# A change to a kernel

A Trainium2 kernel in raw Bass. Each change is traced through the code before it is run; then its result is given, and at the end why.

## The inputs

From the reference program:

~~~python
D_MODEL = 1024
BATCH = 1
SEQ = 1024
DEPTH = 2
DEC_BATCH = 8
DEC_SEQ = 16
PAST_LEN = 256
CHUNK = 64
QBLOCK = 128
N_GROUPS = 4
GROUP_W = D_MODEL // N_GROUPS
MIX_W = N_GROUPS * GROUP_W
EPS = 1e-6
MLA_H = 4
MLA_DN = 64
MLA_DR = 32
MLA_DV = GROUP_W // MLA_H
MLA_R = 128
ROPE_THETA = 10000.0
DIFF_H = 4
DIFF_DH = GROUP_W // (2 * DIFF_H)
SGU_H = 4
SGU_CHUNK = 128
SGU_DC = GROUP_W // SGU_H
GDN_H = 4
GDN_DK = GROUP_W // GDN_H
GDN_DV = GROUP_W // GDN_H
GDN_CONV = 4
GDN_CHUNK = 64
D_FF = 2816
FFN_CONV = 3
T5_BUCKETS = 32
T5_MAX_DIST = 128
IN_COLS = (MLA_H * (MLA_DN + MLA_DR), MLA_R, MLA_DR,
           2 * DIFF_H * DIFF_DH, 2 * DIFF_H * DIFF_DH, 2 * DIFF_H * DIFF_DH,
           GROUP_W, GROUP_W,
           3 * GROUP_W, GROUP_W, GDN_H, GDN_H)
D_IN = sum(IN_COLS)
kernel_name = 'hybrid_streaming_encoder_step'
~~~

The reference program's inputs, by name, type and shape:

~~~text
x_prompt: float32 [1, 1024, 1024]
x_sample: float32 [8, 16, 1024]
cache_mla_latent: float32 [2, 8, 256, 128]
cache_mla_krope: float32 [2, 8, 256, 32]
cache_diff_k: float32 [2, 8, 256, 4, 2, 32]
cache_diff_v: float32 [2, 8, 256, 4, 64]
state_gdn_conv: float32 [2, 8, 3, 768]
state_gdn_s: float32 [2, 8, 4, 64, 64]
state_ffn_conv: float32 [2, 8, 2, 5632]
t5_table: float32 [32, 4]
final_g: float32 [1024]
norm1_g: float32 [2, 1024]
w_in: float32 [2, 1024, 2856]
mla_lat_g: float32 [2, 128]
mla_w_uk: float32 [2, 128, 4, 64]
mla_w_uv: float32 [2, 128, 4, 64]
diff_lam_q1: float32 [2, 32]
diff_lam_k1: float32 [2, 32]
diff_lam_q2: float32 [2, 32]
diff_lam_k2: float32 [2, 32]
diff_sub_g: float32 [2, 64]
sgu_ln_g: float32 [2, 256]
sgu_ln_b: float32 [2, 256]
sgu_w: float32 [2, 4, 128, 128]
sgu_b: float32 [2, 4, 128]
gdn_conv_w: float32 [2, 4, 768]
gdn_a_log: float32 [2, 4]
gdn_dt_bias: float32 [2, 4]
gdn_norm_g: float32 [2, 64]
w_out: float32 [2, 1024, 1024]
norm2_g: float32 [2, 1024]
ffn_w_up: float32 [2, 1024, 5632]
ffn_conv_w: float32 [2, 3, 5632]
ffn_w_down: float32 [2, 2816, 1024]
~~~

## The kernel

This version passes the check below. Parts that the changes do not touch are left out, as marked.

~~~python
from contextlib import ExitStack, contextmanager
import concourse.bass as bass
from concourse import mybir
F32 = mybir.dt.float32
F32R = mybir.dt.float32r
ALU = mybir.AluOpType
ACT = mybir.ActivationFunctionType
AX_X = mybir.AxisListType.X
P = 128
DEPTH = 2
D_MODEL, SEQ, DEC_BATCH, DEC_SEQ, PAST = 1024, 1024, 8, 16, 256
SAMPLE = DEC_BATCH * DEC_SEQ
# ... lines 13 to 16 left out
NB, BLK = 3, TOK // 3
# ... lines 18 to 20 left out
FF_TILES = D_FF // P
# ... lines 22 to 27 left out
MLA_TILES, DIFF_TILES, SGU_TILES, GDN_TILES = 6, 4, 2, 8
# ... lines 29 to 38 left out
CC = {}
_n = 0
for _name, _w in (("ident", P), ("head_put", 32), ("flip", P), ("flip16", P), ("upto", P),
                  ("tri64", P), ("tri16", P), ("blk64", P), ("blk16", P), ("neg64", P), ("neg16", P),
                  ("hc_of_row", 4), ("row_c0", 1), ("row_c1", 1), ("batch_of_row", DEC_BATCH), ("comb", 64)):
    CC[_name] = (_n, _n + _w)
    _n += _w
CCOLS = _n
# ... lines 47 to 64 left out
JOIN_TILES = GDN_TILES + 2
DIFF_ORDER = (2, 3, 0, 1)
ROW = TOK * 4
def ffn_tiles():
    parts = FF_TILES // 2
    tiles, ups = [], 0
    for q in range(parts + 1):
        downs = [("down", q - 1, 2 * q - 2), ("down", q - 1, 2 * q - 1)] if q >= 1 else []
        for i in range(4 if q < parts else 0):
            if i == 3 and q < parts - 1:
                tiles += downs
            tiles.append(("up", ups, (i % 2) * FF_TILES + 2 * q + i // 2))
            ups += 1
        if q >= parts - 1:
            tiles += downs
    return tiles, ups
def build(nc, d):
    top = ExitStack()
    with top:
# ... lines 84 to 87 left out
        def at(name, shape, byte, dtype=F32):
# ... lines 89 to 99 left out
        ones = at("ones", [P, P], 1280)
# ... lines 101 to 104 left out
        cst = at("cst", [P, CCOLS], 2592)
# ... lines 106 to 148 left out
        s_col = at("s_col", [P, PT_TILES, HEADS], R(35, 2176))
        PS = top.enter_context(nc.psum_tensor("PS", [P, 8, 512], F32))
        keep_names = ("w_in0", "w_in1", "w_hi", "w_lo", "x_moved", "kept_out", "out_done", "y_moved", "split_kept0", "split_kept1", "states_out")
        lsem = [top.enter_context(nc.semaphore(n)) for n in keep_names]
        w_loaded, (w_hid, w_lod, x_moved, kept_out, out_done, y_moved, kept0, kept1, states_out) = lsem[0:2], lsem[2:]
        def C(name):
            return cst[:, CC[name][0]:CC[name][1]]
# ... lines 156 to 163 stand in the diff
            for lo in starts:
                hi = lo
                while hi + 1 in nums:
                    hi += 1
                nc.gpsimd.sem_clear(range(lo, hi + 1))
            nc.all_engine_barrier(sem_only=True)
        @contextmanager
        def stage(*names):
            with ExitStack() as st:
                sems = [st.enter_context(nc.semaphore(n)) for n in names]
# ... lines 174 to 252 left out
        def bank(n, b, r=P):
            return PS[0:r, (n * NB + b) % 6, 0:BLK]
        def sgu_stage(l):
# ... lines 256 to 263 left out
            with stage("sgu_par", "prod_ready", "freed_a", "sv_ready", "sv_freed", "vn_ready", "mix_ready", "mix_done",
                       "sgu_out", "sgu_link", "w_masked", "var_recip", "var_root", "sp_arg", "sp_exp", "qn_in") as (block, sems):
                spar, ready, fa, svr, svf, vnr, mr, md, so, lnk, wm, vrc, vrt, sarg, sexp, qnin = sems
# ... lines 267 to 280 left out
                def _(pe):
                    token_products(pe, SV_AT, 264, svr, svf)
                    products(pe, SU_AT, SGU_TILES, ready, {"A": fa}, own)
                    pe.wait_ge(wm, 1)
                    pe.wait_ge(fa, SGU_TILES * NB)
                    for t in range(TT):
                        pe.wait_ge(vnr, t + 1)
                        if t >= 2:
                            pe.wait_ge(md, t - 1)
                        for hh in range(HEADS):
                            r = 64 * (hh % 2)
                            mm = pe.matmul(PS[r:r + 64, t % 2, (hh // 2) * P:(hh // 2 + 1) * P],
# ... lines 293 to 298 stand in the diff
                        w_low(pool, n)
                @block.scalar
                def _(act):
                    w_high(act, SU_AT)
                    act.wait_ge(svr, TT)
                    w_high(act, SU_AT + 1)
                    w_high(act, MLA_W)
                    act.wait_ge(vrc, 1)
                    act.sqrt(bn[:, :, 7], bn[:, :, 7]).then_inc(vrt, 1)
                    for n in range(SGU_TILES):
                        for b in range(NB):
                            act.wait_ge(ready, n * NB + b + 1)
                            act.copy(suT[:, n, b * BLK:(b + 1) * BLK], bank(n, b)).then_inc(fa, 1)
# ... lines 312 to 320 left out
                def _(dve):
                    link = Link(dve, lnk)
                    dve.wait_ge(spar, 48)
                    for e, mask in enumerate(("upto", "tri16")):
                        link(dve.tensor_tensor(wsT[:, e], wsT[:, e], C(mask).unsqueeze(1).to_broadcast([P, HEADS, P]),
# ... lines 326 to 346 left out
                    dve.wait_ge(fa, SGU_TILES * NB)
# ... lines 348 to 363 left out
        def mla_stage(l):
# ... lines 365 to 371 left out
            with stage("mla_aux", "prod_ready", "freed_a", "freed_v", "lat_sq_ready", "lat_sum", "lat_ready", "kr_ready",
                       "mla_link", "kv_out", "lat_recip", "lat_root") as (block, sems):
                (aux, ready, fa, fv, lsq, lsum, lready, krready, lnk, kvout, lrc, lrt) = sems
                freed = {"A": fa, "V": fv}
                @block.sync
                def _(sp):
# ... lines 378 to 387 left out
                    sp.wait_ge(lready, NB)
# ... lines 389 to 392 left out
                def lat_sums(pe, blocks):
                    for b in blocks:
                        pe.wait_ge(lsq, b + 1)
                        if b == 2:
                            pe.wait_ge(lready, 1)
                        pe.matmul(PS[:, 6 + b % 2, 0:BLK], ones[:, :], sq[:, b, :], start=True,
                                  stop=True).then_inc(lsum, 1)
                @block.tensor
                def _(pe):
                    for n in range(MLA_LATE):
# ... lines 403 to 409 left out
                                pe.wait_ge(freed[who], sum(own(v // NB) == who for v in range(u - 5)))
                            for k in range(KD):
                                mm = split_product(pe, PS[:, u % 6, 0:BLK], ws[:, slot, 0, k * P:(k + 1) * P],
                                                   ws[:, slot, 1, k * P:(k + 1) * P], h2[:, 0, k, cols],
                                                   h2[:, 1, k, cols], k == 0, k == KD - 1)
                            mm.then_inc(ready, 1)
                        if n == KR:
# ... lines 417 to 422 stand in the diff
                        w_low(pool, n)
                @block.scalar
                def _(act):
                    def split(n):
                        if n >= 1:
                            act.wait_ge(ready, NB * n)
                        w_high(act, MLA_W + n + 2)
                    split(0)
                    for b in range(NB):
                        act.wait_ge(ready, LAT * NB + b + 1)
                        act.activation(sq[:, b, :], bank(LAT, b), ACT.Square).then_inc(lsq, 1)
                        act.copy(latT[:, b * BLK:(b + 1) * BLK], bank(LAT, b)).then_inc(fa, 1)
# ... lines 435 to 442 left out
                def _(dve):
# ... lines 444 to 446 left out
                    for b in range(NB):
                        cols = slice(b * BLK, (b + 1) * BLK)
                        dve.wait_ge(ready, KR * NB + b + 1)
                        dve.tensor_tensor(tk[0:32, :], bank(KR, b)[0:32], cosT[0:32, cols], ALU.mult)
                        link(dve.tensor_tensor(tk[32:64, :], bank(KR, b)[32:64], sinT[32:64, cols], ALU.mult))
                        link(dve.tensor_copy(bank(KR, b)[0:32], tk[32:64, :]))
                        link(dve.tensor_tensor(krT[64:96, cols], tk[0:32, :], bank(KR, b)[0:32], ALU.add))
                        dve.sem_inc(fv, 1)
                        dve.sem_inc(krready, 1)
                    for b in range(NB):
                        cols = slice(b * BLK, (b + 1) * BLK)
                        dve.wait_ge(lsum, b + 1)
                        dve.wait_ge(fa, b + 1)
# ... lines 460 to 463 left out
                        dve.scalar_tensor_tensor(out=latT[:, cols], in0=latT[:, cols], scalar=G("lat_g"),
                                                 in1=s, op0=ALU.mult, op1=ALU.mult).then_inc(lready, 1)
                    for b in range(NB):
                        dve.wait_ge(ready, QR * NB + b + 1)
                        dve.scalar_tensor_tensor(out=t1[:, b, :], in0=bank(QR, b), scalar=scale,
                                                 in1=cosT[:, b * BLK:(b + 1) * BLK], op0=ALU.mult,
                                                 op1=ALU.mult).then_inc(fv, 1)
                    for b in range(NB):
                        dve.wait_ge(ready, QS * NB + b + 1)
                        link(dve.scalar_tensor_tensor(out=bank(QS, b), in0=bank(QS, b), scalar=scale,
                                                      in1=sinT[:, b * BLK:(b + 1) * BLK], op0=ALU.mult,
                                                      op1=ALU.mult))
                        for hh in range(HEADS):
                            ins = dve.tensor_tensor(qT[64:96, hh, b * BLK:(b + 1) * BLK],
                                                    t1[32 * hh:32 * hh + 32, b, :],
                                                    bank(QS, b)[32 * hh:32 * hh + 32], ALU.add)
# ... lines 480 to 498 left out
        def diff_stage(l, bias_p):
# ... lines 500 to 502 left out
            order += [(n, b) for n in range(2, DIFF_TILES) for b in range(NB)]
            place = {nb: i for i, nb in enumerate(order)}
            with stage("prod_ready", "freed_a", "dv_ready", "dv_freed", "lam_link", "lam_exp", "lam_dot", "bias_in",
# ... lines 506 to 508 left out
                    block, (ready, fa, dvr, dvf, lnk, lexp, ldot, bin_, high, split, hf, hh,
# ... lines 510 to 519 left out
                def _(sp):
                    sp.dma_start(x_keep[:, 2:4, :], x[:, 2:4, :]).then_inc(xa, 16)
                    sp.dma_start(par[:, :], d["par"][l]).then_inc(cin, 16)
                    sp.dma_start(cst[:, :], d["consts"]).then_inc(cin, 16)
# ... lines 524 to 531 left out
                    for n in range(DIFF_TILES):
# ... lines 533 to 535 left out
                        if n == 1:
                            sp.wait_ge(fa, 2 * NB)
                            sp.dma_start(d["o_dk"][l], dkT[:, :, :]).then_inc(out_done, 16)
                    w_load(sp, l, GDN_W + 2)
                    sp.wait_ge(out_done, 16)
                    sp.wait_ge(dvf, TT)
                    sp.dma_start(d["o_dv"][l], dv[:, :, :]).then_inc(out_done, 16)
                    sp.wait_ge(bin_, 16)
                    sp.wait_ge(cin, 32)
# ... lines 545 to 550 stand in the diff
                        if u == 0:
                            pe.wait_ge(flo, 1)
                        if u >= 6:
                            pe.wait_ge(fa, u - 5)
                        cols = slice(b * BLK, (b + 1) * BLK)
                        slot = (DQK_W + n) % SSLOTS
                        for k in range(KD):
                            if n == 0:
                                pe.wait_ge((hld, hlp)[k % 2], b * KD // 2 + k // 2 + 1)
                            mm = split_product(pe, PS[:, u % 6, 0:BLK], ws[:, slot, 0, k * P:(k + 1) * P],
                                               ws[:, slot, 1, k * P:(k + 1) * P], h2[:, 0, k, cols], h2[:, 1, k, cols],
# ... lines 562 to 567 stand in the diff
                        for k in range(1, KD, 2):
                            low(pool, b, k).then_inc(hlp, 1)
                    pool.wait_ge(w_hid, 1)
                    pool.tensor_tensor(ws[:, 0, 1, HALF_W:2 * HALF_W], wf[:, 0, HALF_W:2 * HALF_W],
                                       ws[:, 0, 0, HALF_W:2 * HALF_W].bitcast(F32), ALU.subtract).then_inc(w_lod, 1)
                    lows(0)
                    w_low(pool, DQK_W + 1)
# ... lines 575 to 579 left out
                def _(act):
# ... lines 581 to 595 left out
                    for u, (n, b) in enumerate(order):
# ... lines 597 to 600 left out
                        act.mul(dst, PS[:, u % 6, 0:BLK], 1.0 if n < 2 else 32 ** -0.5).then_inc(fa, 1)
# ... lines 602 to 607 left out
                def _(dve):
# ... lines 609 to 635 left out
                    def lambdas():
# ... lines 637 to 639 left out
                        link(dve.tensor_tensor(lam[:, 46:47], lam[:, 45:46], C("row_c1"), ALU.mult))
                        link(dve.tensor_tensor(lam[:, 47:48], lam[:, 46:47], C("row_c0"), ALU.add))
                    for n in range(DIFF_TILES):
# ... lines 643 to 645 left out
                        for b in range(NB):
                            cols = slice(b * BLK, (b + 1) * BLK)
                            dve.wait_ge(fa, place[n, b] + 1)
# ... lines 649 to 659 left out
        def expand_stage(kT, val, lat_s):
            with stage("wide_ready", "wide_freed", "turned") as (block, (wready, wfreed, tready)):
                @block.tensor
                def _(pe):
                    for pr in range(2):
                        for c in range(2):
                            pe.matmul(PS[:, 2 * pr + c, :], wuk[:, pr * P:(pr + 1) * P],
                                      latT[:, 512 * c:512 * c + 512], start=True, stop=True).then_inc(wready, 1)
                    for t in range(PT_TILES):
                        if t >= 4 and t % 2 == 0:
                            pe.wait_ge(wfreed, t // 2 - 1)
# ... lines 671 to 676 stand in the diff
                        for c in range(2):
                            act.wait_ge(wready, 2 * pr + c + 1)
                            for e in range(2):
                                act.copy(kT[0:64, 2 * pr + e, 512 * c:512 * c + 512],
                                         PS[64 * e:64 * e + 64, 2 * pr + c, :])
                @block.vector
                def _(dve):
                    for t in range(0, PT_TILES, 2):
                        dve.wait_ge(wready, 4 + t + 2)
                        dve.tensor_copy(val[:, t:t + 2, :], PS[:, 4 + (t // 2) % 2, :].rearrange(
                            "p (a c) -> p a c", a=2)).then_inc(wfreed, 1)
# ... lines 688 to 690 left out
                def _(pool):
                    for hh in range(HEADS):
                        pool.tensor_copy(kT[64:96, hh, :], krT[64:96, 0:SEQ])
                    for half in range(2):
                        cols = slice(64 * half, 64 * half + 64)
                        pool.memset(qT[96:97, :, 0:SEQ].rearrange("p h (i c) -> p h i c", c=P)[:, :, :, cols],
                                    1.0 - half)
                        pool.memset(kT[96:97, :, :].rearrange("p h (i c) -> p h i c", c=P)[:, :, :, cols],
                                    NEG * half)
        ATT_SEMS = ("s_ready", "max_done", "p_done", "r_ready", "w_ready", "pt_ready", "pt_done", "av_done", "o_done")
        def latent_attention(block, sems, kT, val, Pb, PTb, stat, tail_done):
# ... lines 702 to 714 left out
            def _(pe):
# ... lines 716 to 726 left out
                def turn(p, c):
# ... lines 728 to 732 left out
                    for e in range(2):
                        for t in tiles(p, c):
                            mm = pe.transpose(PS[:, 4 + e, (t - 4 * c) * P:(t - 4 * c + 1) * P],
                                              prob(p, e)[:, t * P:(t + 1) * P], C("ident"))
# ... lines 737 to 818 left out
        class GdnStart:
            SEMS = ("zeroed", "s0_in", "decay_ready")
            LAG = 3
            MASKS = ("ident", "tri64", "neg64", "tri16", "neg16")
# ... lines 823 to 841 left out
            def decays(self, pe):
                cols8 = PS[:, 3, 384:384 + 8 * TT].rearrange("p (t c) -> p t c", c=8)
                for lo, hi, tri, blk in ((0, PT_TILES, "tri64", "blk64"), (PT_TILES, TT, "tri16", "blk16")):
                    pe.matmul(cols8[:, lo:hi, 0:4], C(tri), gd[:, lo:hi, :], start=True, stop=True)
                    mm = pe.matmul(cols8[:, lo:hi, 4:8], C(blk), gd[:, lo:hi, :], start=True, stop=True)
                mm.then_inc(self.decay_ready, 1)
            def columns(self, dve, link):
                for e, name in enumerate(self.MASKS):
                    for c in range(2):
                        ch = slice(64 * c, 64 * c + 64)
                        dve.tensor_copy(self.near[ch, e, :], C(name)[ch, ch])
# ... lines 853 to 857 left out
        def head_norm_stage(parts, div, eps, prepare=None, sums_of=None, load=None, start=None):
            tiles, BACK = len(parts), 6
            rows = 2 * tiles
            taken = [n for n in range(tiles) if parts[n][2] is not None]
            taken += [n for n in range(tiles) if parts[n][2] is None]
# ... lines 863 to 868 left out
            with stage("eps_ready", "sq_act", "sq_dve", "sum_ready", "recip_done", "root_done", "back_ready", "norm_done",
# ... lines 870 to 879 left out
                def _(sp):
                    for b in range(NB):
                        sp.dma_start(spread[group(b), :], d["consts8"][0:rows, lo:lo + tiles * P]).then_inc(spread_in, 16)
                    if load is not None:
                        load(sp)
                    elif start is not None:
                        start.load(sp)
                if start is not None:
# ... lines 888 to 897 left out
                def _(pe):
                    if start is not None:
                        start.decays(pe)
                    pe.wait_ge(eps_ready, 1)
                    for i in range(TT // NB):
                        for b in range(NB):
                            pe.matmul(PS[32 * b:32 * b + 32, 0, i * P:(i + 1) * P], eps_t[:, b * (TT // NB) + i, :],
                                      C("ident"), start=(i == 0), stop=False, skip_group_check=True)
                    for i, n in enumerate(taken):
                        if i < tiles - 1:
                            pe.wait_ge(sq_act, i + 1)
                        else:
                            pe.wait_ge(sq_dve, 1)
                        for b in range(NB):
# ... lines 912 to 917 stand in the diff
                        n, b = divmod(u, NB)
                        if u >= BACK:
# ... lines 920 to 925 stand in the diff
                    ins = dve.memset(eps_t[:, :, :], div * eps)
                    if sums_of is not None:
                        link(ins)
                        dve.memset(eps_t[:, PT_TILES, 0:HEADS], div * SUB_EPS)
                        e = eps_t[:, 0:PT_TILES, 0:HEADS]
                        link(dve.tensor_tensor(e, sums_of[:, :, :], sums_of[:, :, :], ALU.mult))
                        ins = dve.tensor_scalar(e, e, div * SUB_EPS, None, ALU.mult)
# ... lines 933 to 935 left out
                    if start is not None:
                        start.columns(dve, link)
                    if prepare is not None:
                        prepare(dve, link)
                    for i, n in enumerate(taken):
                        if parts[n][2] is not None:
# ... lines 942 to 958 left out
        def diff_gdn_stage(l, bias):
# ... lines 960 to 974 left out
            ITEMS = JOIN_TILES * TILE_ITEMS + 16
# ... lines 976 to 991 left out
            def weave(attention, projection):
# ... lines 993 to 1000 left out
                assert next(attention, None) is None
            with stage(*names) as (block, sems):
                (s_ready, max_done, p_done, w_ready, pt_ready, pt_done, av_done, o_done, dlnk, kq_in,
                 stacked, aux, ready, fa, pads, cleft, cdone, kept, sout, glnk, left_kept, acc_kept, *row_kept) = sems
                @block.sync
                def _(sp):
# ... lines 1007 to 1018 left out
                    def projection():
                        for t in range(ITEMS):
                            n, j = divmod(t, TILE_ITEMS)
                            if j == 12 and n < JOIN_TILES:
# ... lines 1023 to 1034 left out
                            if j == 0 and 6 <= n < JOIN_TILES:
                                sp.wait_ge(fa, (n + 1) * NB)
# ... lines 1037 to 1054 left out
                def _(pool):
# ... lines 1056 to 1077 left out
                    def projection():
                        def keep_state(n):
                            r = row[:, n % 2, :]
                            pool.wait_ge(fa, (n + 1) * NB)
# ... lines 1082 to 1084 left out
                        for t in range(ITEMS):
                            n, j = divmod(t, TILE_ITEMS)
                            if j == 8 and n < JOIN_TILES:
# ... lines 1088 to 1104 left out
                def _(pe):
                    def attention():
# ... lines 1107 to 1119 left out
                        def turn(v, j):
# ... lines 1121 to 1124 left out
                            for t in range(ts.start, ts.stop):
                                mm = pe.transpose(PS[:, 4, (t % 4) * P:(t % 4 + 1) * P],
                                                  Pb[:, v % 2, 0, t * P:(t + 1) * P], C("ident"))
# ... lines 1128 to 1156 left out
                    def projection():
                        for t in range(ITEMS):
                            n, p = divmod(t, TILE_ITEMS)
                            if n < JOIN_TILES:
# ... lines 1161 to 1165 left out
                                    pe.wait_ge(w_lod, GDN_W + n + 1)
                                if k == 0 and u >= 2:
                                    pe.wait_ge(fa, u - 1)
                                mm = split_product(pe, PS[:, 6 + u % 2, 0:BLK], ws[:, slot, 0, k * P:(k + 1) * P],
                                                   ws[:, slot, 1, k * P:(k + 1) * P], h2[:, 0, k, cols],
                                                   h2[:, 1, k, cols], k == 0, k == KD - 1)
                                if k == KD - 1:
# ... lines 1173 to 1178 stand in the diff
                        link = Link(dve, dlnk)
                        def maxima(v):
                            pair, i, e = att[v]
                            n = P * (i + 1)
                            w = min(n, 256)
                            for c in range(2):
                                dve.wait_ge(s_ready, 2 * v + c + 1)
# ... lines 1186 to 1210 left out
                    def projection():
                        link = Link(dve, glnk)
                        for t in range(ITEMS):
                            n, j = divmod(t - CONV_AT, TILE_ITEMS)
                            if 0 <= n < 6 and j % STEP == 0:
# ... lines 1216 to 1219 left out
                                if tap == 0:
                                    if side == 0:
                                        dve.wait_ge(fa, (n + 1) * NB)
# ... lines 1223 to 1239 left out
                def _(act):
# ... lines 1241 to 1277 left out
                    def projection():
                        for t in range(ITEMS):
                            n, j = divmod(t, TILE_ITEMS)
                            if j == 6 and n < JOIN_TILES:
                                w_high(act, GDN_W + n + 2)
                            u, j = divmod(t - 9, KD)
                            if j == 0 and 0 <= u < JOIN_TILES * NB:
# ... lines 1285 to 1293 left out
                                if n >= GDN_TILES:
                                    act.mul(r[:, b * BLK:(b + 1) * BLK], src,
                                            (MLA_DN + MLA_DR) ** -0.5).then_inc(fa, 1)
                                elif n >= 6:
                                    act.copy(r[:, b * BLK:(b + 1) * BLK], src).then_inc(fa, 1)
                                elif b < 2:
                                    act.copy(r[:, pad + b * BLK:pad + (b + 1) * BLK], src).then_inc(fa, 1)
                                else:
                                    rest = SEQ - 2 * BLK
                                    act.copy(r[:, pad + 2 * BLK:pad + SEQ], src[:, 0:rest])
                                    act.copy(sample_view(r, GDN_TAPS, pad, DEC_SEQ),
                                             src[:, rest:BLK].rearrange("p (b j) -> p b j", b=DEC_BATCH)
                                             ).then_inc(fa, 1)
# ... lines 1307 to 1309 left out
        def gdn_mix_stage(l, begun):
# ... lines 1311 to 1339 left out
            with stage(*names) as (block, sems):
# ... lines 1341 to 1361 left out
                def walk(prep, level, scan):
                    for i in range(5):
                        prep(0, i)
                    for k in range(TT + 1):
                        for s, prep_step in enumerate((1, 2, 3, None, 4, None)):
# ... lines 1367 to 1372 left out
                            if prep_step is not None and k + 1 < TT:
# ... lines 1374 to 1385 left out
                def _(pool):
# ... lines 1387 to 1389 left out
                    for k in range(TT):
# ... lines 1391 to 1396 left out
                        if k == 1:
                            pool.wait_ge(kb_ready, 1)
                            for b in range(DEC_BATCH):
                                ins = pool.tensor_scalar(ktm[:, b, :], kt[:, 0, :], C("batch_of_row")[:, b:b + 1],
# ... lines 1401 to 1407 left out
                def _(pe):
                    def prep(k, i):
                        t = tile_of(k)
                        cols = slice(t * P, (t + 1) * P)
                        if i == 0:
# ... lines 1413 to 1415 left out
                            tri = C("tri64" if t < PT_TILES else "tri16")
# ... lines 1417 to 1425 left out
                        elif i == 1:
                            if k >= 1:
                                pe.wait_ge(qk_done, k)
                            for n in range(4):
                                mm = pe.transpose(PS[:, 4, n * P:(n + 1) * P], y[:, 2 + n, cols], C("ident"))
                            mm.then_inc(kv_ready, 1)
                        elif i == 2:
                            pe.wait_ge(kb_ready, k + 1)
                            pe.wait_ge(gap_arg, k + 1)
                            for n in range(2):
                                mm = pe.transpose(PS[:, 3, n * P:(n + 1) * P], kb[:, n * P:(n + 1) * P], C("ident"))
# ... lines 1437 to 1448 left out
                        else:
                            pe.wait_ge(nt0_done, k + 1)
                            pe.wait_ge(qk_done, k + 1)
                            for o in range(HEADS):
                                for ch in halves:
                                    mm = pe.matmul(PS[ch, 3, o * 64:(o + 1) * 64], NT0[ch, o, :], C("ident")[ch, ch],
# ... lines 1455 to 1482 left out
                    def scan(k, i):
# ... lines 1484 to 1548 left out
                        elif i == 2:
                            pe.wait_ge(ws_copied, 1)
                            for n in range(2):
                                mm = pe.transpose(PS[:, 1, n * P:(n + 1) * P], ws_rows[:, n * P:(n + 1) * P], C("ident"))
                            mm.then_inc(ws_turned, 1)
                        elif i < 5:
# ... lines 1555 to 1557 left out
                            for half in range(2):
                                r = 2 * (i - 3) + half
                                if r >= 2:
                                    pe.wait_ge(st_done, r - 1)
                                for b in (2 * r, 2 * r + 1):
                                    for n in range(2):
                                        mm = pe.matmul(PS[:, half, (2 * (b % 2) + n) * P:(2 * (b % 2) + n + 1) * P],
# ... lines 1565 to 1567 left out
                        if i == 5:
                            pe.wait_ge(vn_done, chunks_before(k + 1))
                            if k >= 1:
                                pe.wait_ge(old_part, k)
                            for n in range(2):
                                for c, r in ((0, 0), (1, 1), (0, 1), (1, 0)):
                                    hh = slice(n * P + 64 * r, n * P + 64 * r + 64)
                                    mm = pe.matmul(PS[halves[r], (6, 7)[c], n * 64:(n + 1) * 64], vn[halves[c], hh],
                                                   QK[halves[c], v, 2 * r + n, :], start=False, stop=True,
# ... lines 1577 to 1582 stand in the diff
                    def prep(k, i):
                        if i == 0:
                            act.wait_ge(dec_ready, k + 1)
                            if k >= 1:
                                act.wait_ge(qd_ready, k)
                            act.activation(flat(Er), PS[:, 3, 256:512], ACT.Exp).then_inc(er_done, 1)
                        elif i == 1:
# ... lines 1590 to 1738 left out
        def out_stage(l):
# ... lines 1740 to 1745 left out
            with stage("prod_ready", "added", "o_high", "o_low", "o_low_pool", "sq_ready", "sq_added", "h_hi") as (
# ... lines 1747 to 1752 left out
                def _(pe):
# ... lines 1754 to 1758 left out
                    for u, (n, b) in enumerate(units):
# ... lines 1760 to 1766 left out
                        for i, k in enumerate(order):
                            if n == 0 and k % 2 == 0:
                                piece_ready(b, k // 2)
                            mm = split_product(pe, bank(n, b), ws[:, slot, 0, k * P:(k + 1) * P],
# ... lines 1771 to 1815 left out
                def _(dve):
# ... lines 1817 to 1819 left out
                    for u, (n, b) in enumerate(units):
# ... lines 1821 to 1823 left out
                        dve.tensor_tensor(xs, xs, bank(n, b), ALU.add).then_inc(added, 1)
# ... lines 1825 to 1829 left out
        def ffn_stages(l):
# ... lines 1831 to 1833 left out
            tiles, ups = f_tiles, f_ups
# ... lines 1835 to 1842 left out
            with stage("aux_in", "up_ready", "up_freed", "down_ready", "added",
# ... lines 1844 to 1847 left out
                    block, (aux, upr, upf, dnr, added, pads, cvd, sld, afl, ahi, alo, kept, sout, lnk, hh, hl, sqr, sqa,
                            smr, rcd, rtd, gin, nwi, nsq, nsm, nrd, nrc, nrt)):
                LAST = FF_TILES // 2 - 1
                def down_unit(u):
                    c, i = divmod(u, KD * NB)
                    if c == LAST:
# ... lines 1854 to 1856 left out
                def _(sp):
# ... lines 1858 to 1864 left out
                    sp.wait_ge(kept, ups)
# ... lines 1866 to 1882 left out
                def _(pe):
                    for n, (kind, c, _) in enumerate(tiles):
                        if kind == "up":
                            pe.wait_ge(w_lod, FFN_W + n + 1)
                            slot = (FFN_W + n) % SSLOTS
                            for b in range(NB):
                                u = c * NB + b
                                if u >= 4:
                                    pe.wait_ge(upf, u - 3)
# ... lines 1892 to 1895 left out
                                    mm = split_product(pe, PS[:, u % 4, 0:BLK], ws[:, slot, 0, k * P:(k + 1) * P],
                                                       ws[:, slot, 1, k * P:(k + 1) * P], h2[:, 0, k, cols],
                                                       h2[:, 1, k, cols], k == 0, k == KD - 1)
                                mm.then_inc(upr, 1)
                                if c == 0:
                                    pe.wait_ge(sqa, b + 1)
                                    pe.matmul(PS[:, 4 + b, 0:BLK], ones[:, :], ss[:, b, :], start=True,
# ... lines 1903 to 1908 stand in the diff
                                if u >= 4:
                                    pe.wait_ge(added, u - 3)
                                cols = slice(b * BLK, (b + 1) * BLK)
                                for e in range(2):
                                    slot = (FFN_W + n - 1 + e) % SSLOTS
                                    mm = split_product(pe, PS[:, 4 + u % 4, 0:BLK], ws[:, slot, 0, m * P:(m + 1) * P],
                                                       ws[:, slot, 1, m * P:(m + 1) * P], a2[:, c % 2, 0, e, cols],
                                                       a2[:, c % 2, 1, e, cols], e == 0, e == 1)
                                mm.then_inc(dnr, 1)
                                if c == LAST and b >= 1 and m == 3:
# ... lines 1919 to 1924 stand in the diff
                        pool.wait_ge(sqr, b + 1)
                        pool.tensor_tensor(ss[:, b, :], ss[:, b, :], sq[b % 2][:, :], ALU.add).then_inc(sqa, 1)
                    pool.memset(row[:, 0:pad], 0.0)
                    pool.wait_ge(aux, 16)
                    for n, (kind, c, t) in enumerate(tiles):
                        if kind == "up":
                            if c >= 1:
# ... lines 1932 to 1935 left out
                        if kind == "up":
                            pool.wait_ge(upf, (c + 1) * NB)
# ... lines 1938 to 1954 left out
                def _(act):
# ... lines 1956 to 1976 left out
                    def next_squares(b):
                        cols = slice(b * BLK, (b + 1) * BLK)
                        for m in range(KD):
                            act.wait_ge(added, (LAST * NB + b) * KD + m + 1)
# ... lines 1981 to 1996 left out
                def _(dve):
# ... lines 1998 to 2011 left out
                    def take(c):
                        for b in range(NB):
# ... lines 2014 to 2021 left out
                            if b < 2:
                                dve.tensor_tensor(row[:, pad + b * BLK:pad + (b + 1) * BLK], src, ss[:, b, :],
                                                  ALU.mult).then_inc(upf, 1)
                            else:
                                rest = SEQ - 2 * BLK
                                dve.tensor_tensor(row[:, pad + 2 * BLK:pad + SEQ], src[:, 0:rest], ss[:, b, 0:rest], ALU.mult)
                                dve.tensor_tensor(sample_view(row, FFN_TAPS, pad, DEC_SEQ),
                                                  src[:, rest:BLK].rearrange("p (b j) -> p b j", b=DEC_BATCH),
                                                  ss[:, b, rest:BLK].rearrange("p (b j) -> p b j", b=DEC_BATCH),
                                                  ALU.mult).then_inc(upf, 1)
                    def convolve(c, t):
                        dve.wait_ge(upf, (c + 1) * NB)
# ... lines 2034 to 2078 left out
                    for n, (kind, c, t) in enumerate(tiles):
# ... lines 2080 to 2085 left out
                        elif tiles[n - 1][0] == "down" and tiles[n - 1][1] == c:
                            for u in range(c * KD * NB, (c + 1) * KD * NB):
# ... lines 2088 to 2090 left out
                                if c == LAST and b >= 1 and m == 5:
                                    dve.wait_ge(nrd, b)
                                    invert_sums(dve, link, PS[:, b - 1, 0:BLK]).then_inc(nrc, 1)
                            assert next(conv, None) is None
        def samples_stage(l, lat_s):
# ... lines 2096 to 2108 left out
            with stage("mla_q_ready", "mla_q_out", "mla_s_ready", "mla_max_done", "mla_p_done", "mla_pn_done",
# ... lines 2110 to 2115 left out
                def weave(latent, diff):
# ... lines 2117 to 2122 left out
                    assert next(latent, None) is None and next(diff, None) is None
# ... lines 2124 to 2128 left out
                def _(pe):
                    def latent():
# ... lines 2131 to 2148 left out
                        for u in range(4):
# ... lines 2150 to 2155 left out
                            for t, keys in enumerate(windows):
                                mm = pe.transpose(PS[:, 3, t * P:(t + 1) * P], mP[:, u % 2, keys], C("ident"))
# ... lines 2158 to 2170 left out
                        for u in range(4):
                            mm = pe.transpose(PS[:, 6, u * P:(u + 1) * P], ol_rows[u // 2][:, u % 2, :], C("ident"))
# ... lines 2173 to 2180 left out
                    def diff():
# ... lines 2182 to 2217 left out
                        for t in range(2):
                            for u in range(4):
                                mm = pe.transpose(PS[:, t, u * P:(u + 1) * P], od_rows[:, u, t * P:(t + 1) * P], C("ident"))
# ... lines 2221 to 2269 left out
                def _(dve):
# ... lines 2271 to 2305 left out
                    def diff():
# ... lines 2307 to 2312 left out
                        for t in range(2):
                            for hc in range(4):
                                ins = dve.tensor_scalar(
                                    qbd[:, t, :, :].rearrange("p b (k q) -> p b k q", k=4)[:, :, hc, :],
                                    o_diff[:, t, SM].rearrange("p (b q) -> p b q", b=DEC_BATCH),
                                    C("hc_of_row")[:, hc:hc + 1], None, ALU.mult)
# ... lines 2319 to 2321 left out
                        for b in range(DEC_BATCH):
# ... lines 2323 to 2326 left out
                            dve.tensor_scalar(comb[:, b % 2, :], C("comb"), dstat[:, 2, b:b + 1], lam[:, 47:48],
# ... lines 2328 to 2342 left out
        def y_stage():
            yT = at("yT", [P, KD, TOK], R(8))
            with stage("sum_ready", "recip_done", "root_done", "y_link", "y_rows", "y_out") as (
                    block, (smr, rcd, rtd, lnk, rows, yo)):
                @block.sync
                def _(sp):
                    for i in range(2 * NB):
                        b, half = divmod(i, 2)
                        ks = slice(KD // 2 * half, KD // 2 * (half + 1))
# ... lines 2352 to 2356 left out
                def _(pe):
                    pe.matmul(PS[:, 7, 0:BLK], ones[:, :], ss[:, NB - 1, :], start=True, stop=True).then_inc(smr, 1)
# ... lines 2359 to 2375 left out
        def start_stage():
# ... lines 2377 to 2384 left out
            with stage("t5_in", "const_in", "x_in0", "x_in1", "x_in2", "w_in", "kept_next", "hot_ready", "t5_out", "t5_stored",
# ... lines 2386 to 2391 left out
                def _(sp):
                    sp.dma_start(t5[:, :], d["t5"]).then_inc(t5_in, 16)
                    sp.dma_start(hot[:, :], d["t5_hot"]).then_inc(t5_in, 16)
                    for b in range(NB):
                        cols = slice(b * BLK, (b + 1) * BLK)
                        sp.dma_start(x[:, :, cols], d["xT"][:, :, cols]).then_inc(x_in[b], 16)
                        if b == 0:
                            sp.dma_start(cst[:, :], d["consts"]).then_inc(const_in, 16)
# ... lines 2400 to 2429 left out
                def _(pe):
                    pe.wait_ge(t5_in, 32)
                    pe.matmul(PS[0:HEADS, 0, :], t5[:, :], hot[:, :], start=True, stop=True).then_inc(hot_ready, 1)
                    for b in range(NB - 1):
                        pe.wait_ge(ssr, b + 1)
                        pe.matmul(PS[:, 4 + b, 0:BLK], ones[:, :], ss[:, b, :], start=True, stop=True).then_inc(smr, 1)
                    pe.wait_ge(const_in, 16)
                    pe.wait_ge(t5_read, 16 * 20)
                    for c in range(2):
                        pe.matmul(PS[:, 1 + c, :], C("flip"), fl[:, 512 * c:512 * c + 512], start=True, stop=True)
                    pe.matmul(PS[:, 3, 0:272], C("flip16"), fl[:, 1024:1296], start=True, stop=True).then_inc(flip_ready, 1)
# ... lines 2441 to 2451 left out
                def _(dve):
# ... lines 2453 to 2457 left out
                    dve.memset(ones[:, :], 1.0)
# ... lines 2459 to 2542 left out
def layouts(a):
# ... lines 2544 to 2611 left out
    cst = np.zeros((P, CCOLS), np.float32)
    def const(name, v):
        cst[:, CC[name][0]:CC[name][1]] = v
    row, col = i[:, None], i[None, :]
    const("ident", row == col)
# ... lines 2617 to 2620 left out
    const("upto", row <= col)
# ... lines 2622 to 2632 left out
    o["consts"] = cst
# ... lines 2634 to 2697 left out
~~~

## The check

Each version is built for the chip and then run in the instruction-level simulator with its race detector on. The run must end, and the outputs must be finite and agree with the reference within bounds. A version can fail by a data race, a semaphore race, a deadlock, NaN or inf, wrong values, a read of memory that it has not written, or a refusal by the build. The simulator fills memory that was never written with NaN and refuses most reads of bytes that still belong to an earlier tile. The race detector takes semaphore waits and drains, with what follows from them, as order. Queue order serves between TensorE's matmuls and transposes, except in the row-tile case below; on another engine it does not order a compute instruction's write after an earlier compute instruction's read, whatever the distance. It also counts as data races, when nothing orders them, two engines on one PSUM bank and 32-partition quadrant, reads included; two matmuls from different row tiles of one tiling mode into one bank and quadrant; and two Pool instructions in which different Q7 cores both read or both write the same 16 partitions, the cores being counted from each operand's start partition. A wait on an engine's compute instruction covers its earlier compute instructions. Most reads of SBUF or PSUM bytes last written under another tensor's name are refused, padding included.

## Change 1, to the kernel above

~~~diff
--- before.py
+++ after.py
@@ -156,8 +156,10 @@
         def G(name, a=0, b=None):
             lo, hi = PC[name]
             return par[:, lo + a:(hi if b is None else lo + b)]
-        def busy_product(pe, out, w=256):
-            pe.matmul(out[:, 0:w], C("ident"), cst[:, CC["upto"][0]:CC["upto"][0] + w], start=True, stop=True)
+        def keep_busy(pe, bank, times):
+            for _ in range(times):
+                for half in range(2):
+                    pe.matmul(PS[:, bank, half * P:(half + 1) * P], ones[:, :], ones[:, :], start=True, stop=True)
         def clear(sems):
             nums = sorted(s.num for s in sems)
             starts = [n for n in nums if n - 1 not in nums]
@@ -293,6 +295,7 @@
                                            sv[:, t, hh * HD:(hh + 1) * HD], wsT[:, int(t == TT - 1), hh, :],
                                            start=True, stop=True)
                         mm.then_inc(mr, 1)
+                    keep_busy(pe, 4, 4)
                 @block.gpsimd
                 def _(pool):
                     for n in range(SU_AT, MLA_W + 2):
@@ -417,6 +420,8 @@
                             lat_sums(pe, range(2))
                         if n == QR:
                             lat_sums(pe, range(2, NB))
+                    pe.wait_ge(lready, NB)
+                    keep_busy(pe, 7, 5)
                 @block.gpsimd
                 def _(pool):
                     for n in range(MLA_W + 2, OUT_W + 2):
@@ -545,6 +550,7 @@
                 @block.tensor
                 def _(pe):
                     pe.matmul(PS[:, 7, 0:BLK], ones[:, :], ss[:, NB - 1, :], start=True, stop=True).then_inc(smr, 1)
+                    keep_busy(pe, 0, 6)
                     for u, (n, b) in enumerate(order):
                         if b == 0:
                             pe.wait_ge(w_lod, DQK_W + n + 1)
@@ -562,6 +568,8 @@
                                                k == 0, k == KD - 1)
                         mm.then_inc(ready, 1)
                     token_products(pe, DV_AT, 256, dvr, dvf)
+                    pe.wait_ge(fa, DIFF_TILES * NB)
+                    keep_busy(pe, 0, 4)
                 @block.gpsimd
                 def _(pool):
                     def lows(b):
@@ -671,6 +679,8 @@
                         pe.matmul(PS[:, 4 + (t // 2) % 2, 256 * (t % 2):256 * (t % 2) + 256],
                                   latT[:, t * P:(t + 1) * P], wuv[:, :], start=True, stop=True).then_inc(wready, 1)
                     pe.transpose(PS[:, 6, 0:P], latT[:, SM], C("ident")).then_inc(tready, 1)
+                    pe.wait_ge(wfreed, 3)
+                    keep_busy(pe, 4, 4)
                 @block.scalar
                 def _(act):
                     for pr in range(2):
@@ -912,6 +922,7 @@
                             mm = pe.matmul(PS[group(b), 0, 0:BLK], C("head_put")[:, 8 * n:8 * n + rows],
                                            part(sq[:, n, :], b), start=False, stop=(i == tiles - 1), skip_group_check=True)
                     mm.then_inc(sum_ready, 1)
+                    keep_busy(pe, 1, 5)
                     pe.wait_ge(spread_in, 16 * NB)
                     pe.wait_ge(root_done, 1)
                     for u in range(tiles * NB):
@@ -920,6 +931,7 @@
                             pe.wait_ge(norm_done, u - BACK + 1)
                         pe.matmul(PS[:, 2 + u % BACK, 0:BLK], spread[group(b), n * P:(n + 1) * P], inv[group(b), :],
                                   start=True, stop=True).then_inc(back_ready, 1)
+                    keep_busy(pe, 1, 2 if start is not None else 5)
                 @block.vector
                 def _(dve):
                     link = Link(dve, lnk)
@@ -1173,6 +1185,8 @@
                                     mm.then_inc(ready, 1)
                             yield True
                     weave(attention(), projection())
+                    pe.wait_ge(fa, JOIN_TILES * NB)
+                    keep_busy(pe, 6, 4)
                 @block.vector
                 def _(dve):
                     def attention():
@@ -1577,6 +1591,7 @@
                                                    skip_group_check=True)
                             mm.then_inc(o_ready, 1)
                     walk(prep, level, scan)
+                    keep_busy(pe, 5, 5)
                 @block.scalar
                 def _(act):
                     act.activation(flat(ec), flat(dc), ACT.Exp).then_inc(ec_ready, 1)
@@ -1903,6 +1918,9 @@
                                               stop=True).then_inc(smr, 1)
                         elif tiles[n - 1][0] == "down" and tiles[n - 1][1] == c:
                             pe.wait_ge(w_lod, FFN_W + n + 1)
+                            if c == LAST:
+                                pe.wait_ge(upf, ups * NB)
+                                keep_busy(pe, 3, 5)
                             pe.wait_ge(alo, 2 * (c + 1))
                             for u in range(c * KD * NB, (c + 1) * KD * NB):
                                 m, b = down_unit(u)
@@ -1919,6 +1937,7 @@
                                     pe.wait_ge(nsm, (KD - 1) * b)
                                     pe.matmul(PS[:, b - 1, 0:BLK], ones[:, :], ss[:, b - 1, :], start=True,
                                               stop=True).then_inc(nrd, 1)
+                    keep_busy(pe, 3, 18)
                 @block.gpsimd
                 def _(pool):
                     for b in range(NB):
~~~

### Trace

1. The hunks, in diff order:
- Helper: `busy_product` goes and `keep_busy(pe, bank, times)` comes. It issues 2*times matmuls of `ones` by `ones` into columns 0:256 of one bank, with no semaphore.
- sgu: bank 4, 4 times, at PE end.
- mla: a wait `lready >= NB`, then bank 7, 5 times.
- diff start: bank 0, 6 times, after the bank 7 sum. diff end: `fa >= DIFF_TILES * NB`, then bank 0, 4 times.
- expand: `wfreed >= 3`, then bank 4, 4 times.
- head_norm: bank 1, 5 times, after the sums; bank 1, 2 or 5 times, at the end.
- diff_gdn: `fa >= JOIN_TILES * NB`, then bank 6, 4 times.
- gdn_mix: bank 5, 5 times, after `walk`.
- ffn: at the LAST downs `upf >= ups * NB`, then bank 3, 5 times; at the end bank 3, 18 times.

2. Helper legality. `ones` is [128,128] F32 in SBUF at byte 1280, set by `dve.memset(ones[:, :], 1.0)` in start_stage. The output is [128,128] fp32, 512 bytes in a bank of 2 KiB, so both halves stay within one bank. Every matmul has start and stop, so nothing accumulates. The old helper read `cst`, which diff_stage reloads by DMA; the new one reads only `ones`, and no printed line rewrites it. Does any caller of the removed `busy_product` remain? None is printed, and the left-out lines cannot settle it. The parameter name `bank` shadows the function `bank` only inside the helper.

3. sgu. BLK is 1152/3 = 384 and TT is 9. `bank(n, b)` for n in 0..1 gives banks 0..5; bank 4 is n=1, b=1. ACT reads it and increments `fa`, and PE already waits `fa >= SGU_TILES * NB` = 6 before the mixing loop. Mixing writes banks `t % 2`, 0 and 1. The banks of `token_products` are left out, but `vnr` reaching 9 means every sv tile has been normalised, so its product has been read. Bank 4 is free by those waits.

4. mla. `lat_sums` writes `6 + b % 2`: b=0 bank 6, b=1 bank 7, b=2 bank 6. DVE waits `lsum`, inverts, and increments `lready` once per b, three in all. A wait for 3 comes after the read of bank 7. Can it deadlock? The DVE loop needs `lsum` 3, and its last increment comes from `lat_sums(pe, range(2, NB))`, issued in the n loop before the wait. It needs `fa` up to 3, which ACT gives after `ready`. KR comes before it on DVE and PE issued KR earlier. Nothing needed follows the new wait. Products use `u % 6`, so never bank 7.

5. diff start. The bank 7 sum carries `smr`, and bank 0 is written next. Could bank 0 still hold a normaliser from the previous stage? ffn puts its next-layer sums in `PS[:, b - 1]`, banks 0 and 1, whereas start_stage puts them in `4 + b`. Both lead to the same diff_stage, so its code cannot read them at one PSUM place; ffn inverts them itself, with `nrc` and `nrt` in its own stage. Unit u=0 then writes bank 0 with start, later on the same queue, and ACT reads it only after `ready`. TensorE matmuls complete in program order according to the Trainium skill's TensorE page, so the product lands last.

6. diff end. ACT increments `fa` once for each of 12 units, and the wait is for 4*3 = 12, reachable since all units were issued before. Bank 0 was read by units 0 and 6, hence free. Are the dv products in bank 0? Their banks are unseen; in sgu `token_products` is followed at once by products into 0..5 with no `svf` wait printed between, which suggests 6 and 7.

7. expand. Pairs of t use banks 4, 5, 4, 5. DVE increments `wfreed` after each read: pair 0 gives 1, pair 1 gives 2, pair 2 gives 3. Bank 4 is last used by pair 2, so 3 is the exact number. DVE still reads bank 5 for pair 3, another bank. ACT reads banks 0..3, and the `tready` transpose is in bank 6.

8. head_norm. Sums are in bank 0 and back products in `2 + u % BACK`, banks 2..7; decays sit in bank 3 at columns 384 up. Bank 1 is not named by any printed line of this stage. The first call follows the closed group (`stop=(i == tiles - 1)`) and disturbs no bits of bank 0. The products at `group(b)` go to banks 0 and 2..7, never to bank 1. Decay values in bank 3 survive, since the filler writes only bank 1. A left-out `prepare` could touch bank 1; no line shows that.

9. diff_gdn. Projection writes `6 + u % 2`, u up to 29. ACT increments `fa` once per unit in each of the four branches, 30 in all, equal to JOIN_TILES*NB = 10*3. Bank 6's last unit is 28, read by then. Printed attention uses bank 4, with projections having 6 and 7 alone. All 30 units are issued by `weave` before the wait, so it ends.

10. gdn_mix. Printed lines name banks 3, 4, 1, 0, 6 and 7. Bank 5 appears only in left-out code, if at all: the inversion levels or a scan product may use it. PE's last printed scan step waits for `vn_done` of all chunks, and vn depends on the inverted tiles, so a levels buffer in bank 5 would have been read. A final state product in bank 5 that DVE reads after PE ends would collide. This place has no new wait, while five others do where reads were outstanding; that alone proves nothing, and it stays open.

11. ffn. FF_TILES is 22, parts 11, ups 44, LAST 10. At q=10 four ups come and then the downs of c=9; at q=11 only the downs of 10. The LAST branch therefore follows every up. `take` increments `upf` once per block, so 132 is reached exactly. DVE's takes need `upr` and `smr` from PE work already issued, and earlier `added` increments come from earlier downs, so the new wait closes no cycle. Bank 3 is `u % 4 == 3`, free at 132. During LAST, downs use 4..7 and next-layer sums use 0 and 1. The final 18 calls touch bank 3 only.

12. Stage ends. The filler carries no increment. Can another engine in the next stage meet it? Printed readers of PSUM wait on a PE increment of their own stage, issued after the filler on the same in-order engine, and a wait on it covers the earlier ones. DVE's in-place PSUM writes, as in `bank(KR, b)[0:32]`, also follow `ready`. What the stage exit drains is not printed.

13. Weighing. Every bank with a visible late reader has a wait whose count covers its last read. The riskiest new accesses are bank 5 after `walk`, whose users are unseen, and bank 4 in expand, which `pe.wait_ge(wfreed, 3)` closes. The forecast is a pass; a bank race in gdn_mix is the main alternative.

Verdict before the run: it passes the check (chance of passing: 80 in 100).

### Result

The version passed the check. It also gave the right result on a Trainium2 chip.

## Why change 1 passed

A near version failed with a data race:

~~~text
RaceCondition: Single-core race (core 0)
WRITE(cst_55) without proper synchronization with prior op READ(cst_55) which is PE instruction #13, but this WRITE is only synchronized with PE instructions through #6. The current op is SDMA packets on HWDGE queue of SP (qSPDynamicHW) engines 0,1,2,3,4,5,6,7,8,9,10,11,12,13,14,15 (#40 on engine 0).
Prior Instruction I-395 :  PE Matmult out=[dt.float32@PS_set:[[4096, 128], [1, 256]]] in=[dt.float32@cst_55_set+416:[[1390, 128], [1, 256]], dt.float32@cst_55_set:[[1390, 128], [1, 128]]] start_tensor_calc=True stop_tensor_calc=True tile_size=(128, 128) tile_position=(0, 0) 
[cut]
~~~

From that version to this one:

~~~diff
--- before.py
+++ after.py
@@ -158,7 +158,7 @@
             return par[:, lo + a:(hi if b is None else lo + b)]
         def keep_busy(pe, bank, times):
-            at = CC["upto"][0]
             for _ in range(times):
-                pe.matmul(PS[:, bank, 0:256], C("ident"), cst[:, at:at + 256], start=True, stop=True)
+                for half in range(2):
+                    pe.matmul(PS[:, bank, half * P:(half + 1) * P], ones[:, :], ones[:, :], start=True, stop=True)
         def clear(sems):
             nums = sorted(s.num for s in sems)
~~~

The easiest place to break was the helper's operands, because its matmuls carry no semaphore. In diff_stage, `keep_busy(pe, 0, 6)` follows only the bank 7 sum. SP meanwhile issues `sp.dma_start(cst[:, :], d["consts"])`, and no printed line makes it wait for PE's matmuls of that stage.

The near helper read `C("ident")` and `cst[:, at:at + 256]`. Its message shows both operands, at `cst_55_set` and `+416`; 416 is the `upto` offset (128+32+128+128). The pair is likely this one: start_stage's printed PE matmuls number 6 (one `hot`, two sums, three flips), the sum is #7, and six single fillers are #8 to #13. The DMA is ordered only through #6.

This version reads `ones[:, :], ones[:, :]`. The only printed write of `ones` is `dve.memset(ones[:, :], 1.0)` in start_stage, so the reload of `cst` has nothing to meet. The deciding rule comes from the message: a DMA's write needs synchronization with a compute instruction's prior read of the same bytes, and here it had none.

On the PSUM side, waits that cover the last read of the filler's bank precede the fillers where readers were outstanding: `lready` 3, `fa` 12, `wfreed` 3 (of 4), `fa` 30 and `upf` 132.

The trace in hindsight. The forecast was right. Step 2 decided it: it saw that `cst` is reloaded by DMA and that the new helper "reads only `ones`", though it did not follow the old operands to a race and step 13 ranked bank 5 higher. Step 11 is false in "The final 18 calls": it is one call with `times` 18, which issues 36 matmuls. The other counts (6, 12, 30, 132, pair 2 in bank 4, five new waits) recount correctly. Steps 3, 5, 6, 8, 10 and 12 leaned on left-out lines or inference. The pass settles, for the simulator, that no unseen use of banks 1 or 5 or of the token banks collides, that no leftover call of `busy_product` breaks the build, and that the stage exits suffice.

To carry over. When filler matmuls without a semaphore are added, check their input operands as well as their output bank: find every DMA or engine write to those inputs in the same stage, and whether it waits for the filler.
